# A change to a kernel

A Trainium2 kernel in Tile for eight cores. Each change is traced through the code before it is run; then its result is given, and at the end why.

## The inputs

From the reference program:

~~~python
D_MODEL = 2048
BATCH = 1
SEQ = 512
DEPTH = 1
CHUNK = 64
N_META = 16
FRONT_PAD = CHUNK - N_META
Q_BLOCK = 128
EPS = 1e-6
RET_WIDTH = D_MODEL // 2
RET_DV = 128
RET_HEADS = RET_WIDTH // RET_DV
RET_DK = 128
RET_QK = RET_HEADS * RET_DK
DIFF_WIDTH = D_MODEL // 2
DIFF_DH = 64
DIFF_DV = 2 * DIFF_DH
DIFF_HEADS = DIFF_WIDTH // DIFF_DV
DIFF_QK = DIFF_HEADS * 2 * DIFF_DH
MIX_WIDTH = RET_WIDTH + DIFF_WIDTH
IN_SIZES = [RET_QK, RET_QK, RET_WIDTH, RET_WIDTH, DIFF_QK, DIFF_QK, DIFF_WIDTH, DIFF_WIDTH]
IN_WIDTH = sum(IN_SIZES)
kernel_name = 'hymba_retention_diffattn_chunk_causal'
_drawn_inputs = setup_float32
def setup_float32(seed: int = 0) -> dict:
    key = jax.random.key(0)
    ks = jax.random.split(key, 13)
    f32 = jnp.float32
    return {
        'x': jax.random.normal(ks[0], (BATCH, SEQ, D_MODEL), f32),
        'meta_tokens': jax.random.normal(ks[1], (N_META, D_MODEL), f32),
        'norm_g': 1.0 + 0.01 * jax.random.normal(ks[2], (DEPTH, D_MODEL), f32),
        'w_in': jax.random.normal(ks[3], (DEPTH, D_MODEL, IN_WIDTH), f32) * D_MODEL ** -0.5,
        'w_out': jax.random.normal(ks[4], (DEPTH, MIX_WIDTH, D_MODEL), f32) * MIX_WIDTH ** -0.5,
        'ret_norm_g': 1.0 + 0.01 * jax.random.normal(ks[5], (DEPTH, RET_WIDTH), f32),
        'diff_norm_g': 1.0 + 0.01 * jax.random.normal(ks[6], (DEPTH, DIFF_WIDTH), f32),
        'lambda_q1': 0.1 * jax.random.normal(ks[7], (DEPTH, DIFF_DH), f32),
        'lambda_k1': 0.1 * jax.random.normal(ks[8], (DEPTH, DIFF_DH), f32),
        'lambda_q2': 0.1 * jax.random.normal(ks[9], (DEPTH, DIFF_DH), f32),
        'lambda_k2': 0.1 * jax.random.normal(ks[10], (DEPTH, DIFF_DH), f32),
        'final_norm_g': 1.0 + 0.01 * jax.random.normal(ks[11], (D_MODEL,), f32),
    }
def setup_float32(seed=0):
    import zlib
    import numpy as np
    out = dict(_drawn_inputs(seed))
    spreads = {}
    factors = {'norm_g': 5.747,
     'ret_norm_g': 55.812,
     'diff_norm_g': 64.0,
     'lambda_q1': 26.864,
     'lambda_k1': 41.952,
     'lambda_q2': 28.925,
     'lambda_k2': 43.862,
     'final_norm_g': 33.7}
    for name, (base, spread) in spreads.items():
        noise = np.random.default_rng([zlib.crc32(name.encode()), seed]).standard_normal(out[name].shape)
        drawn = base * np.exp(spread * noise) if base else spread * noise
        out[name] = __import__('jax').numpy.asarray(drawn.astype(out[name].dtype))
    for name, factor in factors.items():
        out[name] = (out[name] * factor).astype(out[name].dtype)
    return out
def setup_inputs():
    return {k: jnp.asarray(v).astype(jnp.bfloat16) for k, v in setup_float32(0).items()}
~~~

## The kernel

This version passes the check below.

~~~python
import numpy as np
import ml_dtypes
import concourse.bass as bass
from concourse import mybir
BF = mybir.dt.bfloat16
U16 = mybir.dt.uint16
F32 = mybir.dt.float32
ACT = mybir.ActivationFunctionType
ALU = mybir.AluOpType
AX = mybir.AxisListType
D = 2048
KT = 16
NM = 16
EPS = 1e-6
LAM_INIT = 0.8 - 0.6 * float(np.exp(-0.3 * 0))
NEG = -1e30
OCLIP = 2.0**66
OVER = 2.0**108
LMAX = 88.7
LAMCLIP = 2.0**115
def input_shard_spec():
    return {
        "x": (None, ("core_a", "core_b", "hbm"), None),
        "w_out": (None, None, ("core_a", "core_b", "hbm")),
        "ret_norm_g": (None, ("core_a", "core_b", "hbm")),
        "diff_norm_g": (None, ("core_a", "core_b", "hbm")),
        "final_norm_g": (("core_a", "core_b", "hbm"),),
    }
def _tables():
    bf = ml_dtypes.bfloat16
    p = np.arange(128)
    tab = np.zeros((8, 128, 1152), np.float32)
    lin = np.zeros((8, 2, 528), np.float32)
    pos = 48 + np.arange(528)
    for h in range(8):
        s8 = 2.0 ** (2 - h)
        t, s = p[:, None], p[None, :]
        c = np.where(s > t, -2.0 * s8 * (s - t), 0.0)
        c = np.where((t < 64) & (s >= 64), NEG, c)
        tab[h, :, :128] = c
        lg = np.log(np.float32(1.0 - 2.0 ** (-5.0 - h)))
        s, tt = p[:, None], np.arange(512)[None, :]
        dec = np.exp(lg * np.abs(tt - s)) * 128.0**-0.5
        dec = np.where((s >= 64) & (tt < 64), 0.0, dec)
        tab[h, :, 128:640] = dec
        tab[h, :NM, 640:] = np.exp(lg * ((64 + np.arange(512))[None, :] - (48 + np.arange(NM))[:, None])) * 128.0**-0.5
        lin[h, 0] = s8 * 64 * (pos // 64)
        lin[h, 1] = s8 * (pos % 64)
    return tab.astype(bf), lin.astype(bf)
def kernel(tc, ins, outs):
    nc = tc.nc
    out = outs[0]
    x, w_in, w_out = ins["x"], ins["w_in"], ins["w_out"]
    tab_np, lin_np = _tables()
    tab_d = nc.inline_tensor(tab_np, name="tab_const")
    lin_d = nc.inline_tensor(lin_np, name="lin_const")
    def after(inst, other, why):
        tc.add_manual_dep(inst.ins, other.ins.name, mybir.DependencyInfo(mybir.DependencyClass.Sync, mybir.DependencyReason.DATA), reason=why)
    with (
        tc.sbuf_pool(name="const", bufs=1) as cp,
        tc.sbuf_pool(name="work", bufs=3) as wk,
        tc.psum_pool(name="ptr", bufs=2) as ptr,
        tc.psum_pool(name="ppp", bufs=3) as ppp,
        tc.psum_pool(name="pat", bufs=3) as pat,
        tc.manual_schedule(),
    ):
        def psT(shape, nm, dt=BF):
            return ptr.tile(shape, dt, name=nm, tag="tr")
        def psP(shape, nm):
            return ppp.tile(shape, F32, name=nm, tag="pp")
        def psA(shape, nm):
            return pat.tile(shape, F32, name=nm, tag="at")
        xl = cp.tile([80, D], BF, name="xl")
        gv = cp.tile([18, 128], BF, name="gv")
        ws = {g: cp.tile([128, KT, 128], BF, name=f"w_{g}") for g in ("rq", "rk", "dq", "dk")}
        wv = cp.tile([128, KT, 256], BF, name="wv")
        wg = cp.tile([128, KT, 256], BF, name="wg")
        wo = cp.tile([128, KT, 256], BF, name="wo")
        tab = cp.tile([128, 1024], BF, name="tab")
        tabc = cp.tile([128, 128], BF, name="tabc")
        xa = cp.tile([64, 8, 256], BF, name="xa")
        xs = cp.tile([128, 4, 256], BF, name="xs")
        gfin = cp.tile([128, 256], BF, name="gfin")
        lqk = cp.tile([1, 4, 64], BF, name="lqk")
        qd0 = cp.tile([128, 512], BF, name="qd0")
        qd1 = cp.tile([128, 512], BF, name="qd1")
        kd0 = cp.tile([128, 528], BF, name="kd0")
        kd1 = cp.tile([128, 528], BF, name="kd1")
        xq = [cp.tile([128, 4, 528], BF, name=f"xq{q}") for q in range(4)]
        mineq = [cp.tile([128, 4, 64], BF, name=f"mineq{q}") for q in range(4)]
        rbc = cp.tile([128, 528], F32, name="rbc")
        rsend = cp.tile([128, 64], F32, name="rsend")
        ev = [cp.tile([128, 8, 2, 128], BF, name=f"ev{i}") for i in range(4)]
        mine = [cp.tile([128, 2, 128], BF, name=f"mine{i}") for i in range(4)]
        fin = [cp.tile([128, 8, 260 if i == 3 else 258], U16, name=f"fin{i}") for i in range(4)]
        pay = [cp.tile([128, 260 if i == 3 else 258], U16, name=f"pay{i}") for i in range(4)]
        def wload(dst, sec, k0=0, k1=KT):
            src = w_in[0, k0 * 128:k1 * 128, bass.ds(pid * 128 + sec * 1024, 128)].rearrange("(k p) c -> p k c", p=128)
            return nc.sync.dma_start(out=dst, in_=src)
        pid = nc.sync.partition_id()
        nc.scalar.dma_start(out=xl[0:64, :], in_=x[0, :, :])
        nc.scalar.dma_start(out=gv[0:16, :], in_=ins["norm_g"][0, :].rearrange("(k p) -> k p", p=128))
        nc.scalar.dma_start(out=xl[64:80, :], in_=ins["meta_tokens"][:, :])
        wload(ws["dq"][:], 4)
        wload(ws["dk"][:, 0:4, :], 5, 0, 4)
        nc.scalar.preload_act_table(ACT.Exp)
        idf = cp.tile([128, 128], F32, name="idf")
        idb = cp.tile([128, 128], BF, name="idb")
        onesf = cp.tile([128, 128], F32, name="onesf")
        oneb = cp.tile([1, 1], BF, name="oneb")
        mhalf = cp.tile([128, 2], F32, name="mhalf")
        vmT = cp.tile([128, 2, 128], BF, name="vmT")
        nc.gpsimd.memset(idf[:], 0.0)
        nc.gpsimd.affine_select(out=idf[:], in_=idf[:], compare_op=ALU.not_equal, fill=1.0, base=0, pattern=[[-1, 128]], channel_multiplier=1)
        nc.vector.memset(mhalf[:], -0.5)
        nc.vector.tensor_copy(out=idb[:], in_=idf[:])
        nc.vector.memset(onesf[:], 1.0)
        nc.vector.memset(oneb[:], 1.0)
        nc.vector.memset(qd0[64:128, :], 1.0)
        nc.vector.memset(kd1[0:64, :], 0.0)
        nc.vector.memset(qd1[0:64, :], 0.0)
        nc.vector.memset(qd1[0:2, :], 1.0)
        groups = [list(range(8))]
        with tc.collective(replica_groups=groups, shared_outs=[t[:] for t in xq + ev + fin + [rbc, xa]], sems=14) as cc:
            for j, nm in enumerate(("lambda_q1", "lambda_k1", "lambda_q2", "lambda_k2")):
                nc.gpsimd.dma_start(out=lqk[:, j, :], in_=ins[nm][:, :])
            gT = cp.tile([128, 18], F32, name="gT")
            ssq = cp.tile([80, 1], F32, name="ssq")
            rs = cp.tile([80, 1], F32, name="rs")
            junk = cp.tile([80, D], BF, name="junk")
            dgx = cp.tile([80, 80], F32, name="dgx")
            pg = psT([128, 16], "pg")
            nc.tensor.transpose(pg[:], gv[0:16, :], idb[0:16, 0:16])
            nc.vector.tensor_copy(out=gT[:, 0:16], in_=pg[:])
            nc.scalar.activation(out=junk[0:64, :], in_=xl[0:64, :], func=ACT.Square, accum_out=ssq[0:64, :])
            nc.scalar.activation(out=junk[64:80, :], in_=xl[64:80, :], func=ACT.Square, accum_out=ssq[64:80, :])
            evq = []
            for q in range(4):
                if q % 2 == 0:
                    pt = psT([128, 8, 64], "pt")
                o = 4 * (q % 2)
                for kk in range(4):
                    k = 4 * q + kk
                    nc.tensor.transpose(pt[:, o + kk, :], xl[0:64, k * 128:(k + 1) * 128], idb[0:64, 0:64])
                gb = gT[:, 4 * q:4 * q + 4].unsqueeze(2).to_broadcast([128, 4, 64])
                evq.append(nc.vector.tensor_tensor(out=mineq[q][:], in0=pt[:, o:o + 4, :], in1=gb, op=ALU.mult))
            def send_x(q):
                inc = cc.remote_dma_broadcast_einops(xq[q][:, :, 16:528], mineq[q][:], remote_sem=cc.sems[q], repeat="R p k t -> S p k (R t)")
                cc.wait_inc(cc.sems[q], inc, acquire=[xq[q][:, :, 16:528]])
            send_x(0)
            send_x(1)
            def stats(p0, p1, dst):
                n = p1 - p0
                nc.gpsimd.tensor_scalar(out=rs[p0:p1, :], in0=ssq[p0:p1, :], scalar1=1.0 / D, scalar2=EPS, op0=ALU.mult, op1=ALU.add)
                nc.gpsimd.tensor_tensor(out=rs[p0:p1, :], in0=rs[p0:p1, :], in1=mhalf[p0:p1, 0:1], op=ALU.pow)
                dgi = nc.vector.tensor_scalar(out=dgx[p0:p1, 0:n], in0=idf[p0:p1, p0:p1], scalar1=rs[p0:p1, :], scalar2=None, op0=ALU.mult)
                pr = psA([128, 80], "pr")
                nc.tensor.matmul(pr[:, 0:n], lhsT=onesf[p0:p1, :], rhs=dgx[p0:p1, 0:n], start=True, stop=True)
                nc.vector.tensor_copy(out=dst, in_=pr[:, 0:n])
                return dgi
            dgi = stats(0, 64, rsend[:])
            stats(64, 80, rbc[:, 0:16])
            send_x(2)
            send_x(3)
            inc = cc.remote_dma_broadcast_einops(rbc[:, 16:528], rsend[:], remote_sem=cc.sems[4], repeat="R p t -> S p (R t)")
            cc.wait_inc(cc.sems[4], inc, acquire=[rbc[:, 16:528]])
            nc.gpsimd.memset(vmT[:], 0.0)
            ptm = psT([128, 16, 16], "ptm")
            for k in range(KT):
                nc.tensor.transpose(ptm[:, k, :], xl[64:80, k * 128:(k + 1) * 128], idb[64:80, 64:80])
            for q in range(4):
                gm = gT[:, 4 * q:4 * q + 4].unsqueeze(2).to_broadcast([128, 4, 16])
                nc.vector.tensor_tensor(out=xq[q][:, :, 0:16], in0=ptm[:, 4 * q:4 * q + 4, :], in1=gm, op=ALU.mult)
            rhl = cp.tile([1, 2, 528], BF, name="rhl")
            nc.gpsimd.tensor_copy(out=rhl[:, 0, :], in_=rbc[0:1, :])
            nc.gpsimd.tensor_tensor(out=rhl[:, 1, :], in0=rbc[0:1, :], in1=rhl[:, 0, :], op=ALU.subtract)
            after(wload(ws["dk"][:, 4:8, :], 5, 4, 8), evq[0], "between the x quarters")
            after(wload(ws["dk"][:, 8:16, :], 5, 8, 16), evq[1], "between the x quarters")
            after(wload(ws["rk"][:, 0:8, :], 1, 0, 8), dgi, "behind the x exchange")
            nc.sync.dma_start(out=kd0[64:66, :], in_=lin_d[bass.ds(pid, 1), :, :].rearrange("o p f -> (o p) f"))
            nc.sync.dma_start(out=kd1[0:2, :], in_=lin_d[bass.ds(pid, 1), :, :].rearrange("o p f -> (o p) f"))
            nc.sync.dma_start(out=tabc[:], in_=tab_d[bass.ds(pid, 1), :, 0:128].rearrange("o p f -> (o p) f"))
            wload(ws["rk"][:, 8:16, :], 1, 8, 16)
            wload(ws["rq"][:], 0)
            wload(wv[:, :, 0:128], 2)
            wload(wv[:, :, 128:256], 6)
            nc.sync.dma_start(out=tab[:], in_=tab_d[bass.ds(pid, 1), :, 128:1152].rearrange("o p f -> (o p) f"))
            nc.sync.dma_start(out=gv[16:17, :], in_=ins["ret_norm_g"][:, :])
            nc.sync.dma_start(out=gv[17:18, :], in_=ins["diff_norm_g"][:, :])
            wload(wg[:, :, 0:128], 3)
            wload(wg[:, :, 128:256], 7)
            nc.sync.dma_start(out=wo[:], in_=w_out[0].rearrange("(k p) c -> p k c", p=128))
            nc.sync.dma_start(out=gfin[:], in_=ins["final_norm_g"].rearrange("(o c) -> o c", o=1).to_broadcast([128, 256]))
            rqT = cp.tile([128, 512], BF, name="rqT")
            rkT = cp.tile([128, 528], BF, name="rkT")
            def xcol(k, a, n):
                return xq[k // 4][:, k % 4, a:a + n]
            QSPAN = ((16, 256), (272, 256))
            KSPAN = ((0, 272), (272, 256))
            def proj_T(ps, w, span, k0, k1):
                a, n = span
                for k in range(k0, k1):
                    nc.tensor.matmul(ps[:, 0:n], lhsT=w[:, k, :], rhs=xcol(k, a, n), start=k == 0, stop=k == KT - 1)
            def evac(dst, ps, p0, p1, span, c0):
                a, n = span
                nc.vector.tensor_tensor(out=dst[p0:p1, c0:c0 + n], in0=ps[p0:p1, 0:n], in1=rbc[p0:p1, a:a + n], op=ALU.mult)
            acc = [psP([128, 512], "pj") for _ in range(3)] + [psA([128, 512], "pj")]
            plan = [("dq", QSPAN[0]), ("dk", KSPAN[0]), ("dk", KSPAN[1]), ("dq", QSPAN[1])]
            order = {0: (0, 3, 1, 2), 1: (0, 3, 1, 2), 2: (0, 3, 1, 2), 3: (0, 1, 2, 3)}
            for q in range(4):
                for m in order[q]:
                    proj_T(acc[m], ws[plan[m][0]], plan[m][1], 4 * q, 4 * q + 4)
            AT = {}
            ST = {}
            nlam = cp.tile([128, 1], F32, name="nlam")
            def scores(i, c):
                nk = 16 + 128 * (i + 1)
                pieces = [(0, nk)] if nk <= 512 else [(0, 272), (272, nk)]
                npc = len(pieces)
                if c == 0:
                    l = wk.tile([128, 2, 2], F32, name="l", tag="l", bufs=4)
                    ST[i] = (l, [], npc)
                l, P, _ = ST[i]
                q, k, kp = (qd0, kd0, 66) if c == 0 else (qd1, kd1, 128)
                mx = wk.tile([128, 2], F32, name="mx", tag="mx", bufs=4)
                bias = wk.tile([128, 1], F32, name="bias", tag="bias", bufs=4)
                Pt = wk.tile([128, 528], BF, name=f"P{c}", tag=f"P{c}", bufs=3)
                pss = []
                for j, (a, b) in enumerate(pieces):
                    ps = psA([128, 512], "sc")
                    last = b == nk
                    nc.tensor.matmul(ps[:, 0:b - a], lhsT=q[0:kp, 128 * i:128 * i + 128], rhs=k[0:kp, a:b], start=True, stop=not last)
                    if last:
                        nc.tensor.matmul(ps[:, b - a - 128:b - a], lhsT=idb[:], rhs=tabc[:], start=False, stop=True)
                    nc.vector.tensor_reduce(out=mx[:, j:j + 1], in_=ps[:, 0:b - a], axis=AX.X, op=ALU.max)
                    pss.append(ps)
                if npc == 2:
                    nc.vector.tensor_scalar(out=bias[:], in0=mx[:, 0:1], scalar1=mx[:, 1:2], scalar2=-0.125, op0=ALU.max, op1=ALU.mult)
                else:
                    nc.vector.tensor_scalar(out=bias[:], in0=mx[:, 0:1], scalar1=-0.125, scalar2=None, op0=ALU.mult)
                for j, (a, b) in enumerate(pieces):
                    nc.scalar.activation(out=Pt[:, a:b], in_=pss[j][:, 0:b - a], func=ACT.Exp, scale=0.125, bias=bias[:], accum_out=l[:, c, j:j + 1])
                P.append(Pt)
            DG = {}
            def weights(i):
                l, P, npc = ST[i]
                r = wk.tile([128, 2], F32, name="r", tag="r", bufs=4)
                if npc == 2:
                    nc.vector.tensor_tensor(out=r[:], in0=l[:, :, 0], in1=l[:, :, 1], op=ALU.add)
                    nc.vector.reciprocal(out=r[:], in_=r[:])
                else:
                    nc.vector.reciprocal(out=r[:], in_=l[:, :, 0])
                dg0 = wk.tile([128, 128], BF, name="dg0", tag="dg0", bufs=2)
                dg1 = wk.tile([128, 128], BF, name="dg1", tag="dg1", bufs=2)
                nc.vector.tensor_scalar(out=dg0[:], in0=idb[:], scalar1=r[:, 0:1], scalar2=None, op0=ALU.mult)
                nc.vector.tensor_scalar(out=dg1[:], in0=idb[:], scalar1=r[:, 1:2], scalar2=nlam[:], op0=ALU.mult, op1=ALU.mult)
                DG[i] = (dg0, dg1)
            def combine(i):
                P = ST[i][1]
                dg0, dg1 = DG[i]
                at = cp.tile([128, 128 * (i + 2)], BF, name=f"at{i}")
                blocks = [0] + [16 + 128 * j for j in range(i + 1)]
                for g0 in range(0, len(blocks), 4):
                    grp = blocks[g0:g0 + 4]
                    pt = psA([128, 512], "pat")
                    for m, a in enumerate(grp):
                        nc.tensor.matmul(pt[:, 128 * m:128 * m + 128], lhsT=P[0][:, a:a + 128], rhs=dg0[:], start=True, stop=False)
                        nc.tensor.matmul(pt[:, 128 * m:128 * m + 128], lhsT=P[1][:, a:a + 128], rhs=dg1[:], start=False, stop=True)
                    n = 128 * len(grp)
                    nc.scalar.copy(out=at[:, 128 * g0:128 * g0 + n], in_=pt[:, 0:n])
                AT[i] = at
            rcol = cp.tile([128, 5], F32, name="rcol")
            ljunk = cp.tile([1, 64], F32, name="ljunk")
            lsum = cp.tile([1, 2], F32, name="lsum")
            lexp = cp.tile([1, 2], F32, name="lexp")
            lneg = cp.tile([1, 1], F32, name="lneg")
            for j in range(2):
                nc.vector.scalar_tensor_tensor(out=ljunk[:], in0=lqk[:, 2 * j, :], scalar=1.0, in1=lqk[:, 2 * j + 1, :], op0=ALU.mult, op1=ALU.mult, accum_out=lsum[:, j:j + 1])
            nc.vector.tensor_scalar_min(out=lsum[:], in0=lsum[:], scalar1=LMAX)
            nc.scalar.activation(out=lexp[:], in_=lsum[:], func=ACT.Exp)
            nc.vector.scalar_tensor_tensor(out=lneg[:], in0=lexp[:, 1:2], scalar=-LAM_INIT, in1=lexp[:, 0:1], op0=ALU.add, op1=ALU.subtract)
            nc.vector.tensor_scalar(out=lneg[:], in0=lneg[:], scalar1=LAMCLIP, scalar2=-LAMCLIP, op0=ALU.min, op1=ALU.max)
            pl = psA([128, 1], "pl")
            nc.tensor.matmul(pl[:], lhsT=onesf[0:1, :], rhs=lneg[:], start=True, stop=True)
            pk = [psP([128, 512], "pk") for _ in range(2)]
            proj_T(pk[0], ws["rk"], KSPAN[0], 0, 8)
            evac(qd0, acc[0], 0, 64, QSPAN[0], 0)
            evac(kd0, acc[1], 0, 64, KSPAN[0], 0)
            evac(qd1, acc[0], 64, 128, QSPAN[0], 0)
            evac(kd1, acc[1], 64, 128, KSPAN[0], 0)
            nc.vector.tensor_copy(out=nlam[:], in_=pl[:])
            scores(0, 0)
            scores(0, 1)
            evac(qd0, acc[3], 0, 64, QSPAN[1], 256)
            evac(qd1, acc[3], 64, 128, QSPAN[1], 256)
            proj_T(pk[1], ws["rk"], KSPAN[1], 0, 8)
            scores(1, 0)
            scores(1, 1)
            evac(kd0, acc[2], 0, 64, KSPAN[1], 272)
            evac(kd1, acc[2], 64, 128, KSPAN[1], 272)
            proj_T(pk[0], ws["rk"], KSPAN[0], 8, 16)
            nc.scalar.copy(out=rkT[:, 0:272], in_=pk[0][:, 0:272])
            weights(0)
            scores(2, 0)
            scores(2, 1)
            proj_T(pk[1], ws["rk"], KSPAN[1], 8, 16)
            combine(0)
            weights(1)
            nc.scalar.copy(out=rkT[:, 272:528], in_=pk[1][:, 0:256])
            pc = psT([128, 5], "pc", F32)
            for i, c0 in enumerate((16, 144, 272, 400, 0)):
                for j in range(2):
                    nc.tensor.matmul(pc[:, i:i + 1], lhsT=rhl[:, j, c0:c0 + 128], rhs=oneb[:], start=j == 0, stop=j == 1)
            nc.vector.tensor_copy(out=rcol[:], in_=pc[:])
            pq = [psP([128, 512], "pq") for _ in range(2)]
            proj_T(pq[0], ws["rq"], QSPAN[0], 0, 8)
            combine(1)
            scores(3, 0)
            weights(2)
            proj_T(pq[0], ws["rq"], QSPAN[0], 8, 16)
            scores(3, 1)
            evac(rqT, pq[0], 0, 128, QSPAN[0], 0)
            proj_T(pq[1], ws["rq"], QSPAN[1], 0, 8)
            combine(2)
            weights(3)
            proj_T(pq[1], ws["rq"], QSPAN[1], 8, 16)
            evac(rqT, pq[1], 0, 128, QSPAN[1], 256)
            V = {}
            vm = cp.tile([128, 256], BF, name="vm")
            AR = {}
            PV = {}
            arm = cp.tile([128, 512], BF, name="arm")
            def values(i, k0=0, k1=KT):
                if k0 == 0:
                    PV[i] = psP([128, 512], "pv")
                for k in range(k0, k1):
                    nc.tensor.matmul(PV[i][:, 0:256], lhsT=xcol(k, 16 + 128 * i, 128), rhs=wv[:, k, :], start=k == 0, stop=k == KT - 1)
                if k1 == KT:
                    v = cp.tile([128, 256], BF, name=f"v{i}")
                    nc.scalar.activation(out=v[:], in_=PV[i][:, 0:256], func=ACT.Copy, scale=rcol[:, i:i + 1])
                    V[i] = v
            def ret_scores(j):
                n = 512 - 128 * j
                ps = psA([128, 512], "rsc")
                nc.tensor.matmul(ps[:, 0:n], lhsT=rkT[:, 16 + 128 * j:144 + 128 * j], rhs=rqT[:, 128 * j:512], start=True, stop=True)
                ar = cp.tile([128, n], BF, name=f"ar{j}")
                nc.vector.scalar_tensor_tensor(out=ar[:], in0=ps[:, 0:n], scalar=rcol[:, j:j + 1], in1=tab[:, 0:n], op0=ALU.mult, op1=ALU.mult)
                AR[j] = ar
            values(0, 0, 8)
            ret_scores(0)
            values(0, 8, 16)
            combine(3)
            ret_scores(1)
            psm = psP([128, 2, 16], "pvm")
            for h in range(2):
                for k in range(KT):
                    nc.tensor.matmul(psm[:, h, :], lhsT=wv[:, k, 128 * h:128 * h + 128], rhs=xcol(k, 0, 16), start=k == 0, stop=k == KT - 1)
            nc.vector.tensor_tensor(out=vmT[:, :, 0:16], in0=psm[:], in1=rbc[:, 0:16].unsqueeze(1).to_broadcast([128, 2, 16]), op=ALU.mult)
            ps = psA([128, 512], "rscm")
            nc.tensor.matmul(ps[:], lhsT=rkT[:, 0:128], rhs=rqT[:], start=True, stop=True)
            nc.vector.scalar_tensor_tensor(out=arm[:], in0=ps[:], scalar=rcol[:, 4:5], in1=tab[:, 512:1024], op0=ALU.mult, op1=ALU.mult)
            pg2 = psT([128, 18], "pg2")
            nc.tensor.transpose(pg2[:], gv[0:18, :], idb[0:18, 0:18])
            nc.vector.tensor_scalar(out=gT[:, 16:17], in0=pg2[:, 16:17], scalar1=0.5, scalar2=None, op0=ALU.mult)
            nc.vector.tensor_scalar(out=gT[:, 17:18], in0=pg2[:, 17:18], scalar1=0.5 * (1.0 - LAM_INIT), scalar2=None, op0=ALU.mult)
            values(1, 0, 8)
            pt = psT([128, 2, 128], "pvt")
            for h in range(2):
                nc.tensor.transpose(pt[:, h, :], vmT[:, h, :], idb[:])
            nc.scalar.copy(out=vm[:], in_=pt[:].rearrange("p h e -> p (h e)"))
            ret_scores(2)
            ret_scores(3)
            values(1, 8, 16)
            onT = [cp.tile([128, 2, 128], BF, name=f"onT{i}") for i in range(4)]
            ON = {}
            def attend(i):
                at = AT[i]
                po = psA([128, 256], "po")
                nc.tensor.matmul(po[:, 128:256], lhsT=at[:, 0:128], rhs=vm[:, 128:256], start=True, stop=False)
                for j in range(i + 1):
                    nc.tensor.matmul(po[:, 128:256], lhsT=at[:, 128 * (j + 1):128 * (j + 2)], rhs=V[j][:, 128:256], start=False, stop=j == i)
                nc.tensor.matmul(po[:, 0:128], lhsT=arm[:, 128 * i:128 * i + 128], rhs=vm[:, 0:128], start=True, stop=False)
                for j in range(i + 1):
                    nc.tensor.matmul(po[:, 0:128], lhsT=AR[j][:, 128 * (i - j):128 * (i - j) + 128], rhs=V[j][:, 0:128], start=False, stop=j == i)
                st = wk.tile([128, 6], F32, name="st", tag="st", bufs=4)
                mv = wk.tile([128, 3], F32, name="mv", tag="mv", bufs=4)
                sc = wk.tile([128, 2], F32, name="sc2", tag="sc2", bufs=4)
                jk = wk.tile([128, 128], F32, name="jk", tag="jk", bufs=2)
                dss = wk.tile([128, 1], F32, name="dss", tag="dss", bufs=4)
                od = wk.tile([128, 128], F32, name="od", tag="od", bufs=2)
                on = wk.tile([128, 256], BF, name="on", tag="on", bufs=2)
                nc.vector.tensor_scalar(out=od[:], in0=po[:, 128:256], scalar1=OCLIP, scalar2=-OCLIP, op0=ALU.min, op1=ALU.max)
                nc.scalar.activation(out=jk[:], in_=od[:], func=ACT.Square, scale=2.0**-10, accum_out=dss[:])
                nc.vector.bn_stats(out=st[:], in_=po[:, 0:128])
                nc.vector.bn_aggr(out=mv[:, 0:2], in_=st[:])
                nc.vector.tensor_scalar(out=mv[:, 2:3], in0=dss[:], scalar1=OVER, scalar2=2.0**13, op0=ALU.min, op1=ALU.mult)
                nc.gpsimd.tensor_scalar(out=sc[:], in0=mv[:, 1:3], scalar1=EPS, scalar2=None, op0=ALU.add)
                nc.gpsimd.tensor_tensor(out=sc[:], in0=sc[:], in1=mhalf[:], op=ALU.pow)
                nc.vector.scalar_tensor_tensor(out=sc[:, 1:2], in0=dss[:], scalar=OVER, in1=sc[:, 1:2], op0=ALU.is_lt, op1=ALU.mult)
                nc.vector.tensor_scalar(out=on[:, 128:256], in0=od[:], scalar1=sc[:, 1:2], scalar2=None, op0=ALU.mult)
                nc.vector.tensor_scalar(out=on[:, 0:128], in0=po[:, 0:128], scalar1=mv[:, 0:1], scalar2=sc[:, 0:1], op0=ALU.subtract, op1=ALU.mult)
                ON[i] = on
            def turn(i):
                pt = psT([128, 2, 128], "pon")
                for h in range(2):
                    nc.tensor.transpose(pt[:, h, :], ON[i][:, 128 * h:128 * h + 128], idb[:])
                for h in range(2):
                    nc.scalar.activation(out=onT[i][:, h, :], in_=pt[:, h, :], func=ACT.Copy, scale=gT[:, 16 + h:17 + h])
            PG = {}
            def gate_mm(i, h):
                if h == 0:
                    PG[i] = psP([128, 2, 128], "pgate")
                for k in range(KT):
                    nc.tensor.matmul(PG[i][:, h, :], lhsT=wg[:, k, 128 * h:128 * h + 128], rhs=xcol(k, 16 + 128 * i, 128), start=k == 0, stop=k == KT - 1)
            def gate_mix(i):
                a = 16 + 128 * i
                z = wk.tile([128, 2, 128], BF, name="z", tag="z", bufs=2)
                th = wk.tile([128, 2, 128], BF, name="th", tag="th", bufs=2)
                zo = wk.tile([128, 2, 128], BF, name="zo", tag="zo", bufs=2)
                nc.vector.tensor_tensor(out=z[:], in0=PG[i][:], in1=rbc[:, a:a + 128].unsqueeze(1).to_broadcast([128, 2, 128]), op=ALU.mult)
                nc.scalar.activation(out=th[:], in_=z[:], func=ACT.Tanh, scale=0.5)
                nc.vector.tensor_tensor(out=zo[:], in0=z[:], in1=onT[i][:], op=ALU.mult)
                nc.vector.scalar_tensor_tensor(out=mine[i][:], in0=th[:], scalar=1.0, in1=zo[:], op0=ALU.add, op1=ALU.mult)
                inc = cc.remote_dma_broadcast_einops(ev[i][:].rearrange("p r h t -> p r (h t)"), mine[i][:].rearrange("p h t -> p (h t)"), remote_sem=cc.sems[5 + i], repeat="R p f -> S p R f")
                cc.wait_inc(cc.sems[5 + i], inc, acquire=[ev[i][:]])
            def outproj(i):
                nh = 2 if i == 3 else 1
                w = 256 // nh
                for h in range(nh):
                    c0 = h * w
                    py = psP([128, 256], "py")
                    nc.tensor.matmul(py[:, 0:w], lhsT=idb[:], rhs=xs[:, i, c0:c0 + w], start=True, stop=False)
                    for k in range(KT):
                        nc.tensor.matmul(py[:, 0:w], lhsT=ev[i][:, k % 8, k // 8, :], rhs=wo[:, k, c0:c0 + w], start=False, stop=k == KT - 1)
                    hj = wk.tile([128, 256], BF, name="hj", tag="hj", bufs=2)
                    nc.scalar.activation(out=hj[:, 0:w], in_=py[:, 0:w], func=ACT.Square, accum_out=pay[i][:, 256 + 2 * h:258 + 2 * h].bitcast(F32))
                    hg = nc.vector.tensor_tensor(out=pay[i][:, c0:c0 + w].bitcast(BF), in0=py[:, 0:w], in1=gfin[:, c0:c0 + w], op=ALU.mult)
                inc = cc.remote_dma_broadcast_einops(fin[i][:], pay[i][:], remote_sem=cc.sems[9 + i], repeat="R p f -> S p R f")
                cc.wait_inc(cc.sems[9 + i], inc, acquire=[fin[i][:]])
                return hg
            FS = {}
            def factor(i):
                fs = wk.tile([128, 1], F32, name="fs", tag="fs", bufs=4)
                nc.vector.tensor_reduce(out=fs[:], in_=fin[i][:, :, 256:].bitcast(F32), axis=AX.XY, op=ALU.add)
                nc.gpsimd.tensor_scalar(out=fs[:], in0=fs[:], scalar1=1.0 / D, scalar2=EPS, op0=ALU.mult, op1=ALU.add)
                nc.gpsimd.tensor_tensor(out=fs[:], in0=fs[:], in1=mhalf[:, 0:1], op=ALU.pow)
                FS[i] = fs
            def store(i, a=0, b=8):
                if a == 0:
                    OT[i] = wk.tile([128, 8, 256], BF, name="ot", tag="ot", bufs=4)
                nc.vector.tensor_scalar(out=OT[i][:, a:b, :], in0=fin[i][:, a:b, 0:256].bitcast(BF), scalar1=FS[i][:], scalar2=None, op0=ALU.mult)
                rows = out[0, 128 * i:128 * i + 128, :].rearrange("p (r f) -> p r f", r=8)
                return nc.sync.dma_start(out=rows[:, a:b, :], in_=OT[i][:, a:b, :])
            OT = {}
            attend(0)
            inc = cc.remote_dma_broadcast_einops(xa[:], xl[0:64, :].rearrange("p (s f) -> p s f", s=8), remote_sem=cc.sems[13], rearrange="R p S f -> S p R f")
            cc.wait_inc(cc.sems[13], inc, acquire=[xa[:]])
            for h in range(2):
                nc.sync.dma_start(out=xs[64 * h:64 * h + 64, :, :], in_=xa[:, h::2, :])
            values(2)
            attend(1)
            values(3)
            turn(0)
            attend(2)
            gate_mm(0, 0)
            turn(1)
            attend(3)
            gate_mm(0, 1)
            gate_mix(0)
            turn(2)
            gate_mm(1, 0)
            gate_mm(1, 1)
            turn(3)
            gate_mix(1)
            for i in (2, 3):
                gate_mm(i, 0)
                gate_mm(i, 1)
                gate_mix(i)
            outproj(0)
            outproj(1)
            factor(0)
            store(0)
            outproj(2)
            factor(1)
            hg3 = outproj(3)
            after(store(1), hg3, "behind the last exchange")
            factor(2)
            store(2)
            factor(3)
            store(3, 0, 4)
            store(3, 4, 8)
~~~

## The check

Each version is built for the chip and then run in the instruction-level simulator with its race detector on. The run must end, and the outputs must be finite and agree with the reference within bounds. A version can fail by a data race, a semaphore race, a deadlock, NaN or inf, wrong values, a read of memory that it has not written, or a refusal by the build. The simulator fills memory that was never written with NaN and refuses most reads of bytes that still belong to an earlier tile. Tile gives a tile its slot at its first write; tiles of one tag take their slots in the order in which the code first writes them, while other ready work may be reordered; a deadlock over slots is found when the kernel is built.

## Change 1, to the kernel above

~~~diff
--- before.py
+++ after.py
@@ -149,34 +149,35 @@
                 cc.wait_inc(cc.sems[q], inc, acquire=[xq[q][:, :, 16:528]])
             send_x(0)
             send_x(1)
-            def stats(p0, p1, dst):
+            def stats(p0, p1):
                 n = p1 - p0
                 nc.gpsimd.tensor_scalar(out=rs[p0:p1, :], in0=ssq[p0:p1, :], scalar1=1.0 / D, scalar2=EPS, op0=ALU.mult, op1=ALU.add)
                 nc.gpsimd.tensor_tensor(out=rs[p0:p1, :], in0=rs[p0:p1, :], in1=mhalf[p0:p1, 0:1], op=ALU.pow)
-                dgi = nc.vector.tensor_scalar(out=dgx[p0:p1, 0:n], in0=idf[p0:p1, p0:p1], scalar1=rs[p0:p1, :], scalar2=None, op0=ALU.mult)
+                return nc.vector.tensor_scalar(out=dgx[p0:p1, 0:n], in0=idf[p0:p1, p0:p1], scalar1=rs[p0:p1, :], scalar2=None, op0=ALU.mult)
+            def spread(p0, p1, dst):
+                n = p1 - p0
                 pr = psA([128, 80], "pr")
                 nc.tensor.matmul(pr[:, 0:n], lhsT=onesf[p0:p1, :], rhs=dgx[p0:p1, 0:n], start=True, stop=True)
-                nc.vector.tensor_copy(out=dst, in_=pr[:, 0:n])
-                return dgi
-            dgi = stats(0, 64, rsend[:])
-            stats(64, 80, rbc[:, 0:16])
+                return nc.vector.tensor_copy(out=dst, in_=pr[:, 0:n])
+            stats(0, 64)
+            spread(0, 64, rsend[:])
+            stats_meta = stats(64, 80)
             send_x(2)
             send_x(3)
+            vz = nc.gpsimd.memset(vmT[:], 0.0)
+            after(vz, stats_meta, "the statistics follow the first keys' load")
             inc = cc.remote_dma_broadcast_einops(rbc[:, 16:528], rsend[:], remote_sem=cc.sems[4], repeat="R p t -> S p (R t)")
             cc.wait_inc(cc.sems[4], inc, acquire=[rbc[:, 16:528]])
-            nc.gpsimd.memset(vmT[:], 0.0)
-            ptm = psT([128, 16, 16], "ptm")
-            for k in range(KT):
-                nc.tensor.transpose(ptm[:, k, :], xl[64:80, k * 128:(k + 1) * 128], idb[64:80, 64:80])
-            for q in range(4):
-                gm = gT[:, 4 * q:4 * q + 4].unsqueeze(2).to_broadcast([128, 4, 16])
-                nc.vector.tensor_tensor(out=xq[q][:, :, 0:16], in0=ptm[:, 4 * q:4 * q + 4, :], in1=gm, op=ALU.mult)
-            rhl = cp.tile([1, 2, 528], BF, name="rhl")
-            nc.gpsimd.tensor_copy(out=rhl[:, 0, :], in_=rbc[0:1, :])
-            nc.gpsimd.tensor_tensor(out=rhl[:, 1, :], in0=rbc[0:1, :], in1=rhl[:, 0, :], op=ALU.subtract)
+            def meta_columns():
+                ptm = psT([128, 16, 16], "ptm")
+                for k in range(KT):
+                    nc.tensor.transpose(ptm[:, k, :], xl[64:80, k * 128:(k + 1) * 128], idb[64:80, 64:80])
+                for q in range(4):
+                    gm = gT[:, 4 * q:4 * q + 4].unsqueeze(2).to_broadcast([128, 4, 16])
+                    nc.vector.tensor_tensor(out=xq[q][:, :, 0:16], in0=ptm[:, 4 * q:4 * q + 4, :], in1=gm, op=ALU.mult)
             after(wload(ws["dk"][:, 4:8, :], 5, 4, 8), evq[0], "between the x quarters")
             after(wload(ws["dk"][:, 8:16, :], 5, 8, 16), evq[1], "between the x quarters")
-            after(wload(ws["rk"][:, 0:8, :], 1, 0, 8), dgi, "behind the x exchange")
+            after(wload(ws["rk"][:, 0:8, :], 1, 0, 8), stats_meta, "behind the x exchange")
             nc.sync.dma_start(out=kd0[64:66, :], in_=lin_d[bass.ds(pid, 1), :, :].rearrange("o p f -> (o p) f"))
             nc.sync.dma_start(out=kd1[0:2, :], in_=lin_d[bass.ds(pid, 1), :, :].rearrange("o p f -> (o p) f"))
             nc.sync.dma_start(out=tabc[:], in_=tab_d[bass.ds(pid, 1), :, 0:128].rearrange("o p f -> (o p) f"))
@@ -209,7 +210,13 @@
             order = {0: (0, 3, 1, 2), 1: (0, 3, 1, 2), 2: (0, 3, 1, 2), 3: (0, 1, 2, 3)}
             for q in range(4):
                 for m in order[q]:
+                    if q == 0 and m == 1:
+                        spread(64, 80, rbc[:, 0:16])
+                        meta_columns()
                     proj_T(acc[m], ws[plan[m][0]], plan[m][1], 4 * q, 4 * q + 4)
+            rhl = cp.tile([1, 2, 528], BF, name="rhl")
+            nc.gpsimd.tensor_copy(out=rhl[:, 0, :], in_=rbc[0:1, :])
+            nc.gpsimd.tensor_tensor(out=rhl[:, 1, :], in0=rbc[0:1, :], in1=rhl[:, 0, :], op=ALU.subtract)
             AT = {}
             ST = {}
             nlam = cp.tile([128, 1], F32, name="nlam")
~~~

### Trace

1. The hunks, in order.
 - `stats` loses `dst` and returns only the `dgx` write. A new `spread` holds the ones-matmul, its `pr` tile (tag "at") and the copy to `dst`.
 - Rows 0:64 still get both halves at once. The meta rows get `stats` only, kept as `stats_meta`.
 - The `vmT` memset moves ahead of the `rbc` broadcast (semaphore 4), with an added edge on `stats_meta`.
 - The `ptm` transposes (tag "tr") and the four `xq[q][:, :, 0:16]` writes become `meta_columns()`, run later.
 - The `rk` load is tied to `stats_meta` instead of `dgi`.
 - In the projection loop, at q=0, m=1, `spread(64, 80, rbc[:, 0:16])` and `meta_columns()` are called.
 - `rhl` and its two gpsimd ops move behind the loop.

2. The split of `stats`. Does `spread` find its operands? `stats(0, 64)` writes `dgx[0:64, 0:64]` and `stats(64, 80)` writes `dgx[64:80, 0:16]`. `spread(64, 80)` reads `onesf[64:80, :]` and `dgx[64:80, 0:16]`, so K=16 and both operands start at partition 64. The output is [128,16] fp32 in one bank. Between the write and the late read nothing else writes `dgx`; the two regions are on disjoint partitions. The dependency DVE to PE is tracked by Tile. Closed by `rhs=dgx[p0:p1, 0:n]`.

3. Names. `stats_meta` is an instruction from `nc.vector.tensor_scalar`, the same kind of object `dgi` was. `vz` is the object returned by a gpsimd memset, used through `.ins`, as `after` uses the others. The discarded return of `stats(0, 64)` is not used anywhere; the only reader of `dgi` was the `rk` load, which was rewritten. `rhl` is first read in the `pc` matmuls, long after its new place. Both late calls stay inside the `with tc.collective` block.

4. The `vmT` memset and its edge. Can it close a cycle? `vz` on gpsimd waits for `stats_meta` on the vector queue. `stats_meta` needs `rs[64:80]` from two gpsimd ops that stand before `vz`, which need `ssq[64:80]` from the scalar engine's second Square, which needs the `meta_tokens` load issued from the scalar queue. In the vector queue, what stands before `stats_meta` is the early memsets, the writes of `idb` and `gT`, the four `evq` multiplies, the first `dgx` and the `rsend` copy. The copy waits for `spread(0, 64)` on the PE, which precedes every projection. None of these needs `vz` or the `rbc` exchange. No cycle. The later `vmT[:, :, 0:16]` write still follows the memset, which zeroes columns 16:128 read by the transposes.

5. The exchange of `rbc`. The send still reads `rsend`, written by `spread(0, 64, rsend[:])`, earlier in the code. Each peer writes only `rbc[:, 16:528]`, starting at byte 64 of each row. The late local write covers `rbc[:, 0:16]`, bytes 0 to 63. Could the two collide because they may now overlap in time? The bytes are disjoint, so there is no race. The semaphores 0 to 4 keep their senders, counts and single wait each: `remote_sem=cc.sems[4]` and `cc.wait_inc(cc.sems[4], inc, acquire=[rbc[:, 16:528]])` are unchanged.

6. The `rk` load. It waits on `stats_meta` rather than `dgi`. On the sync queue it stands after `dk` 4:8 and 8:16, which wait on `evq[0]` and `evq[1]`. By step 4 `stats_meta` is independent of all sync loads, so the queue moves on. The first loads behind it that are needed are `kd0[64:66]`, `kd1[0:2]` and `tabc` for `scores(0, ·)`; no earlier producer of `stats_meta` needs them.

7. The loop by hand. `order[0]` is (0, 3, 1, 2).
 - q=0, m=0: `dq`, span (16,256), k 0..3, into `acc[0]`; reads `xq[0]` columns 16:272.
 - q=0, m=3: `dq`, span (272,256), into `acc[3]`; reads columns 272:528.
 - q=0, m=1: first the meta statistics and columns, then `dk`, span (0,272). This is the first read of columns 0:16.
 - q=0, m=2: span (272,256), no meta column.
 - q=1 and q=2: m=1 reads `xq[1]` and `xq[2]` columns 0:272, written at q=0 since `meta_columns` loops all four q. q=3 is (0,1,2,3), same.
 So is any of columns 0:16 read before it is written? The first reader, `proj_T(acc[1], ...)` at q=0, follows the write in the code, so Tile makes a read-after-write edge. The guard `q == 0 and m == 1` holds exactly once.

8. Write-after-read in `xq[0]`. The two earlier projections read columns from 16 upward; the new write takes 0:16. Even if an access box were treated as overlapping, the vector write would just wait on PE work already issued, and the PE's next work waits on the vector. That is one direction at a time.

9. Queue cycle across cores. The PE now reaches `spread(64, 80)` only after `acc[0]` and `acc[3]` of q=0, which need `xq[0]` from all peers. Does any core's send of `xq[0..3]` or `rsend` need the late block? The sends need `mineq` and `rsend`, both before it on the vector and PE queues. On the gpsimd side, `rhl` moved behind and waits for `rbc[:, 0:16]`; the sends stand before it. The next gpsimd work of any consequence is in `attend`. No loop forms.

10. "tr" slots (2). First writes: `pg`, `pt`(q0,1), `pt`(q2,3), `ptm`, `pc`. The order is unchanged. `ptm` needs two of the earlier three freed, and the `gT` copy and the `evq` multiplies that release them precede everything late. Closed.

11. "at" slots (3). First writes were pr, pr, acc[3], pl, sc; they are now pr, acc[3], pr, pl, sc. `acc[3]` is held until `evac(qd0, acc[3], ...)` and the `qd1` one, which come after `scores(0, 1)` on the vector queue. Can `pl`, `sc`(0,0) and `sc`(0,1) get by with two slots? `pr` of the meta rows is released by its copy before `acc[1]` starts, `pl` by the `nlam` copy, which stands before `scores(0, 0)`. Two free slots serve pl, sc, sc in turn. If slots rotated strictly, the first listing would put the second `sc` on `acc[3]`'s slot (pr 0, pr 1, acc[3] 2, pl 0, sc 1, sc 2), with its reduce ahead of the `evac` that frees it; that order passes, so the slot comes from the free ones. The new listing leaves the same number free.

12. PSUM accumulation. `acc[0]` and `acc[3]` have open groups while `pr` and `ptm` are written. The Trainium skill's PSUM page says that a starting matmul clears bits over the whole 2 KiB bank, and that a 2-byte transpose clears its bank too. The live tiles are in separate banks: 2 + 3 + 3 tiles of one bank each, 8 in all. The open groups keep their bits. Transpose runs of 16 bf16 have even length and start at multiples of 32 bytes, so pairs stay aligned.

13. `rhl`. It reads `rbc[0:1, :]` on gpsimd: columns 0:16 from the vector copy in the loop, 16:528 from the exchange, acquired earlier. The second op reads partition 0 of `rhl` written by the first, on the same engine, with Tile's dependency. `evac(kd0, acc[1], ...)` reads `rbc` 0:272 after the copy on the same engine, with Tile's dependency. No new instruction touches PSUM from gpsimd.

14. Weighing. No step left a fault. The riskiest new access is the late write of `xq[q][:, :, 0:16]` in the middle of projections that read the same tiles; it is closed by the spans starting at 16 for the two earlier projections and by `if q == 0 and m == 1` standing before the first span that starts at 0. The residual risk is slot or queue order under the manual schedule, answered in steps 9 and 11. The forecast is a pass.

Verdict before the run: it passes the check (chance of passing: 88 in 100).

### Result

The version passed the check.

## Why change 1 passed

A near version read memory that it had not written, or went out of bounds:

~~~text
concourse.bass_interp.WorkerFailure: Worker process crashed during simulation: 1 (exit code 1), 2 (exit code 1)
Worker 1 raised RuntimeError: Attempt to read data for sbuf tensor rbc_138 (id: 33) accessed memory that's partially uninitialized
(The other workers' errors are in this exception's `raised`, and on stderr.)
~~~

From that version to this one:

~~~diff
--- before.py
+++ after.py
@@ -176,7 +176,4 @@
                     gm = gT[:, 4 * q:4 * q + 4].unsqueeze(2).to_broadcast([128, 4, 16])
                     nc.vector.tensor_tensor(out=xq[q][:, :, 0:16], in0=ptm[:, 4 * q:4 * q + 4, :], in1=gm, op=ALU.mult)
-            rhl = cp.tile([1, 2, 528], BF, name="rhl")
-            nc.gpsimd.tensor_copy(out=rhl[:, 0, :], in_=rbc[0:1, :])
-            nc.gpsimd.tensor_tensor(out=rhl[:, 1, :], in0=rbc[0:1, :], in1=rhl[:, 0, :], op=ALU.subtract)
             after(wload(ws["dk"][:, 4:8, :], 5, 4, 8), evq[0], "between the x quarters")
             after(wload(ws["dk"][:, 8:16, :], 5, 8, 16), evq[1], "between the x quarters")
@@ -218,4 +215,7 @@
                         meta_columns()
                     proj_T(acc[m], ws[plan[m][0]], plan[m][1], 4 * q, 4 * q + 4)
+            rhl = cp.tile([1, 2, 528], BF, name="rhl")
+            nc.gpsimd.tensor_copy(out=rhl[:, 0, :], in_=rbc[0:1, :])
+            nc.gpsimd.tensor_tensor(out=rhl[:, 1, :], in0=rbc[0:1, :], in1=rhl[:, 0, :], op=ALU.subtract)
             AT = {}
             ST = {}
~~~

The sensitive place is `rbc[:, 0:16]`. In the kernel before the change, `stats(64, 80, rbc[:, 0:16])` wrote these 16 columns before the two `rhl` instructions. Now `spread(64, 80, rbc[:, 0:16])` runs inside the projection loop at `q == 0 and m == 1`. The `rbc` broadcast fills only `rbc[:, 16:528]`, so that call is the only writer of columns 0:16.

`nc.gpsimd.tensor_copy(out=rhl[:, 0, :], in_=rbc[0:1, :])` reads all 528 columns. A dependency is traced from an earlier write to a later read, so the copy must follow the `spread(64, 80, rbc[:, 0:16])` call in the code, as it does here by standing behind the loop. The `evac` of `acc[1]` and the `vmT` multiply also come later.

The near version differs only in having the three `rhl` lines before the loop. There the copy has no preceding writer for 16 of its 528 columns, and `acquire=[rbc[:, 16:528]]` covers only the other 512. The message says `rbc_138` was "partially uninitialized", which fits. It names no reading instruction, but the three moved lines are the only difference, and the `rhl` copy is the first of the two that read `rbc`.

The rule, that a read gets its dependency from an earlier write in the code, shows in the code and fits the message. The new `xq` columns satisfy it too: the first two projections start at columns 16 and 272.

On a chip. No chip run of this version is shown, and a pass in the simulator leaves that open.

The trace in hindsight. The forecast was right. Step 13 decided it: it names both sources of `rbc[0:1, :]`, columns 0:16 from the copy in the loop and 16:528 from the exchange, with the `rhl` reads after both. Two are loose in wording. Step 3 says that `rhl` is first read in the `pc` matmuls, while the subtract beside it reads `rhl[:, 0, :]` first, as step 13 says. Step 14 lets both earlier spans start at 16, while the second starts at 272. The recounted slots (2 + 3 + 3 banks), the "at" order pr, acc[3], pr, pl, sc, and the spans agree with the code. Step 14 ranks the `xq` write as riskiest; the near version's failure lies in `rbc`. The pass settles the doubts about slots and queue order in steps 9 and 11 for the build and the simulator only. Step 11 infers from the earlier pass that slots come from the free ones.

To carry over. When a write of part of a buffer is moved later, list every reader of that part, readers of the whole buffer included, on every engine, and check that each still follows the write in the code; an exchange that fills the other columns does not cover the gap.
